# A change to a kernel

A Trainium2 kernel in raw Bass. Each change is traced through the code before it is run; then its result is given, and at the end why.

## The inputs

From the reference program:

~~~python
D_MODEL = 1024
BATCH = 1
SEQ = 512
DEPTH = 1
HEAD_DIM = 64
A_HEADS = 6
A_PATTERNS = ((128, 1), (512, 4), (2048, 16))
A_BLOCK = 128
B_HEADS = 4
B_KEY_DIM = 128
B_VAL_DIM = 64
B_CHUNK = 64
C_HEADS = 6
C_BLOCK = 256
C_TOPK = 3
C_QCHUNK = 32
N_BUCKETS = 32
MAX_DISTANCE = 2048
D_FF = 2816
CONV_WIDTH = 3
PLE_DIM = 256
EPS = 1e-6
NEG_BIG = -1e30
A_WIDTH = A_HEADS * HEAD_DIM
B_QK_WIDTH = B_HEADS * B_KEY_DIM
B_V_WIDTH = B_HEADS * B_VAL_DIM
C_WIDTH = C_HEADS * HEAD_DIM
MIX_WIDTH = A_WIDTH + B_V_WIDTH + C_WIDTH
IN_SPLIT_SIZES = (A_WIDTH, A_WIDTH, A_WIDTH, B_QK_WIDTH, B_QK_WIDTH, B_V_WIDTH, B_V_WIDTH, C_WIDTH, C_WIDTH, C_WIDTH)
IN_WIDTH = sum(IN_SPLIT_SIZES)
kernel_name = 'hybrid_dilated_hgrn2_moba_convffn'
_drawn_inputs = setup_inputs
def setup_inputs(seed: int = 0) -> dict:
    key = jax.random.key(seed)
    ks = jax.random.split(key, 17)
    f32 = jnp.float32
    def nrm(k, shape, scale):
        return jax.random.normal(k, shape, f32) * scale
    def gain(k, shape):
        return 1.0 + 0.02 * jax.random.normal(k, shape, f32)
    return {
        'x': nrm(ks[0], (BATCH, SEQ, D_MODEL), 1.0),
        'p': nrm(ks[1], (DEPTH, BATCH, SEQ, PLE_DIM), 1.0),
        'rel_bias': nrm(ks[2], (A_HEADS + C_HEADS, N_BUCKETS), 0.5),
        'norm_mix': gain(ks[3], (DEPTH, D_MODEL)),
        'w_in': nrm(ks[4], (DEPTH, D_MODEL, IN_WIDTH), D_MODEL ** -0.5),
        'w_out': nrm(ks[5], (DEPTH, MIX_WIDTH, D_MODEL), MIX_WIDTH ** -0.5),
        'lower_bounds': nrm(ks[6], (DEPTH, B_QK_WIDTH), 0.1),
        'hgrn_gnorm': gain(ks[7], (DEPTH, B_VAL_DIM)),
        'norm_ffn': gain(ks[8], (DEPTH, D_MODEL)),
        'w_up': nrm(ks[9], (DEPTH, D_MODEL, 2 * D_FF), D_MODEL ** -0.5),
        'conv_w': nrm(ks[10], (DEPTH, CONV_WIDTH, 2 * D_FF), CONV_WIDTH ** -0.5),
        'conv_b': nrm(ks[11], (DEPTH, 2 * D_FF), 0.01),
        'w_down': nrm(ks[12], (DEPTH, D_FF, D_MODEL), D_FF ** -0.5),
        'norm_ple': gain(ks[13], (DEPTH, D_MODEL)),
        'w_pe': nrm(ks[14], (DEPTH, PLE_DIM, D_MODEL), PLE_DIM ** -0.5),
        'w_pg': nrm(ks[15], (DEPTH, D_MODEL, D_MODEL), D_MODEL ** -0.5),
        'norm_final': gain(ks[16], (D_MODEL,)),
    }
def setup_inputs(seed=0):
    import zlib
    import numpy as np
    out = dict(_drawn_inputs(seed))
    spreads = {}
    factors = {'norm_mix': 6.067,
     'hgrn_gnorm': 8.0,
     'norm_ffn': 15.294,
     'conv_b': 29.46,
     'norm_ple': 200.0,
     'norm_final': 23.335,
     'w_pg': 22.928,
     'p': 8.0,
     'w_pe': 8.0}
    for name, (base, spread) in spreads.items():
        noise = np.random.default_rng([zlib.crc32(name.encode()), seed]).standard_normal(out[name].shape)
        drawn = base * np.exp(spread * noise) if base else spread * noise
        out[name] = __import__('jax').numpy.asarray(drawn.astype(out[name].dtype))
    for name, factor in factors.items():
        out[name] = (out[name] * factor).astype(out[name].dtype)
    return out
~~~

## The kernel

This version passes the check below. Parts that the changes do not touch are left out, as marked.

~~~python
from contextlib import ExitStack
import numpy as np
import concourse.bass as bass
from concourse import mybir
ALU = mybir.AluOpType
ACT = mybir.ActivationFunctionType
F32 = mybir.dt.float32
F32R = mybir.dt.float32r
I32 = mybir.dt.int32
P = 128
SEQ = 512
D = 1024
KT = D // P
TT = SEQ // P
HEAD = 64
FF = 2816
FT = FF // P
# ... lines 18 to 21 left out
HEADS = 12
PAIRS = HEADS // 2
B_HEADS = 4
LEVELS = 9
MASKED_LEVELS = 6
HALF_LEVEL = 7
TABLE = SEQ + P
LOG_FLOOR = float(np.log(1e-30))
# ... lines 30 to 78 left out
UP_PAIRS = UP_ROUND // 2
UP_ROUNDS = (2 * FT - UP_PEELED) // UP_ROUND
assert UP_PEELED + UP_ROUNDS * UP_ROUND == 2 * FT
RAW = 3
SPLIT = 3
# ... lines 84 to 94 stand in the diff
def tick_places(slot):
    return {PROJ - 1: (4, 5, 6, 7), PROJ: (1, 3, 4, 6), PROJ + 1: (0, 1, 2, 3)}.get(slot, (1, 3, 5, 7))
LAST_VALUES = 4
def values_place(slot):
    return 2
# ... lines 100 to 108 left out
def rel_bucket(d):
# ... lines 110 to 113 left out
    return min(N_BUCKETS - 1, exact + int(np.log(d / exact) / np.log(MAX_DISTANCE / exact) * (N_BUCKETS - exact)))
def shape_constants():
    square = np.concatenate([np.eye(P), np.ones((P, P)), np.kron(np.eye(2), np.ones((HEAD, HEAD))), np.eye(P)[::-1]], 1)
    onehot = np.zeros((N_BUCKETS, TABLE))
    extra = np.full((HEADS, TABLE), NEG_BIG)
    for j in range(TABLE):
        d = SEQ - 1 - j
        onehot[rel_bucket(d), j] = 1
        if d >= 0:
            seen = (d <= 128) + (d % 4 == 0) + (d % 16 == 0)
# ... lines 124 to 130 stand in the diff
        masks.append((j // (2 * s) == i // (2 * s)) & (j % (2 * s) < s) & (i % (2 * s) >= s))
    return {
        "c_square": square.astype(np.float32),
        "c_onehot": onehot.astype(np.float32),
        "c_extra": extra.astype(np.float32),
        "c_masks": np.concatenate(masks, 1).astype(np.int32),
    }
def build(nc, a, out):
    bias_dram = nc.dram_tensor("bias_table", [HEADS, TABLE], F32, kind="Internal").ap()
    with ExitStack() as ctx:
        def sb(name, shape, dt=F32, stack=ctx):
            return stack.enter_context(nc.sbuf_tensor(name, shape, dt))
        def sem(name):
            return ctx.enter_context(nc.semaphore(name))
# ... lines 145 to 151 left out
        ident, ones, half_ones, flip = (square[:, i * P:(i + 1) * P] for i in range(4))
# ... lines 153 to 159 left out
        stat_bits = sb("stat_bits", [P, 2, TT], I32)
        parts = sb("parts", [P, TT, KT])
        mixing = ExitStack()
        q_both = sb("q_both", [P, 3, 2, SEQ], F32R, mixing)
        k_both = sb("k_both", [P, 3, 2, SEQ], F32R, mixing)
        k_lo = sb("k_lo", [P, 3, SEQ], F32R, mixing)
# ... lines 166 to 188 stand in the diff
        mixing.close()
        setup = ExitStack()
        sb("under_setup", [P, 68 * 1024 // 4], F32, setup)
        x_rows = sb("x_rows", [P, TT, D], F32, setup)
        vec_rows = sb("vec_rows", [4 * KT + 1, P], F32, setup)
# ... lines 194 to 211 left out
        banks = [ctx.enter_context(nc.psum_tensor(f"bank{i}", [P, 512], F32)) for i in range(8)]
        acc, score, turned, outs = banks[0:2], banks[2:4], banks[4:6], banks[6:8]
        PE_BANK = (2, 3, 6, 7)
        HALF_BANKS = ((banks[3], banks[7]), (banks[4], banks[5]))
        raw_full = [sem(f"raw_full{i}") for i in range(RAW)]
        whi_ready, wlo_ready, unit_done = sem("whi_ready"), sem("wlo_ready"), sem("unit_done")
        acc_taken = sem("acc_taken")
        ident_in, square_in, masks_in, vec_in, conv_in, table_in = (
            sem(s) for s in ("ident_in", "square_in", "masks_in", "vec_in", "conv_in", "table_in"))
        x_in = [sem(f"x_in{t}") for t in range(TT)]
        filled = sem("filled")
        vec_turned, vec_ready, conv_turned, conv_ready = (
            sem(s) for s in ("vec_turned", "vec_ready", "conv_turned", "conv_ready"))
        x_kept_dve, x_kept_act = sem("x_kept_dve"), sem("x_kept_act")
        table_sum, table_ready, table_out = sem("table_sum"), sem("table_ready"), sem("table_out")
        x_turned, x_ready, sq_ready, sumsq_ready = (sem(s) for s in ("x_turned", "x_ready", "sq_ready", "sumsq_ready"))
        h_hi_ready, h_lo_ready = sem("h_hi_ready"), sem("h_lo_ready")
        rows_squared, newton, diag_ready, row_spread, r_ready = (
            sem(s) for s in ("rows_squared", "newton", "diag_ready", "row_spread", "r_ready"))
# ... lines 231 to 238 stand in the diff
        q_hi_ready, q_ready, k_hi_ready, k_ready = (sem(s) for s in ("q_hi_ready", "q_ready", "k_hi_ready", "k_ready"))
        bias_in = [sem("bias_in0"), sem("bias_in1")]
        scored, logits, exped, inverted, normed = (sem(s) for s in ("scored", "logits", "exped", "inverted", "normed"))
        probs_turned, probs_t_ready, weighted = (sem(s) for s in ("probs_turned", "probs_t_ready", "weighted"))
        mix_hi_ready, mix_ready = sem("mix_hi_ready"), sem("mix_ready")
        tap2_ready, tap1_ready, tap0_ready, silu_ready, prod_ready = (
            sem(s) for s in ("tap2_ready", "tap1_ready", "tap0_ready", "silu_ready", "prod_ready"))
        act_hi_ready, act_ready = sem("act_hi_ready"), sem("act_ready")
        p_in, p_turned, p_hi_ready, p_ready = (sem(s) for s in ("p_in", "p_turned", "p_hi_ready", "p_ready"))
        pe_done, pe_kept, sig_ready, gated = sem("pe_done"), sem("pe_kept"), sem("sig_ready"), sem("gated")
        gain_in, y_turned, y_kept, y_squared = (sem(s) for s in ("gain_in", "y_turned", "y_kept", "y_squared"))
        half_done, half_taken, half_sig, half_gated, half_x, half_turned, half_kept = (
            sem(s) for s in ("half_done", "half_taken", "half_sig", "half_gated", "half_x", "half_turned", "half_kept"))
        mean_sum, mean_ready, y_ln, y_guess, y_rstd = (
            sem(s) for s in ("mean_sum", "mean_ready", "y_ln", "y_guess", "y_rstd"))
        y_dve, y_act, stored = (sem(s) for s in ("y_dve", "y_act", "stored"))
        block = ctx.enter_context(nc.Block())
        GROUP_OF = {g[2]: i for i, g in enumerate(GROUPS)}
        GROUP_AT = {(g[0], g[1]): i for i, g in enumerate(GROUPS)}
        def wait_taken(eng, group, rnd=0):
            kind, index, _ = GROUPS[group]
            if kind == "x":
# ... lines 261 to 269 stand in the diff
            return sum(ticks_before_values(u + 1) <= m for u in V_UNITS)
        w_dram = {name: a[name][0] for name in ("w_in", "w_out", "w_up", "w_down", "w_pe", "w_pg")}
        @block.sync
        def _(sp):
            def load_unit(u, rnd=0):
# ... lines 275 to 277 left out
                src = w_dram[name][k0 * P:(k0 + nk) * P, bass.ds(rnd * (UP_PAIRS * P) + c0, ncol)]\
# ... lines 279 to 294 left out
            sp.dma_start(masks[:, :], a["c_masks"]).then_inc(masks_in, 16)
# ... lines 296 to 314 left out
        def _(pe):
            def products(bank, slot, k, nc_cols, c, x_hi, x_lo, first, last):
                at = k * nc_cols + c
                hi, lo = w_hi[:, slot, at:at + P], w_lo[:, slot, at:at + P]
                pe.matmul(bank, hi, x_hi, start=first, stop=False)
                pe.matmul(bank, hi, x_lo, start=False, stop=False)
                return pe.matmul(bank, lo, x_hi, start=False, stop=last)
# ... lines 322 to 327 left out
            def sum_squares(stage):
                pe.wait_ge(sumsq_ready, KT * stage)
                pe.matmul(turned[0][:, :], ones, sumsq[:, :], start=True, stop=True).then_inc(squares_summed, 1)
            def spread_row():
                pe.wait_ge(diag_ready, 1)
                pe.matmul(turned[1][:, :], ones, scratch[:, 0, :], start=True, stop=True).then_inc(row_spread, 1)
            def b_round(n):
                level, pair = n // 2, n % 2
                if n < 2:
# ... lines 337 to 384 stand in the diff
                wait_taken(pe, GROUP_OF[unit])
                steps_turned = ticks_before_values(unit + 1) - TURN_LAG
                if steps_turned > 0:
                    pe.wait_ge(probs_t_ready, min(steps_turned, STEPS))
                if g:
                    pe.wait_ge(v_ready, g)
                for t in range(TT):
                    mm = pe.transpose(turned[0][:, t * P:(t + 1) * P], v_t[:, t * P:(t + 1) * P], ident)
                mm.then_inc(v_turned, 1)
            def step_score(n):
# ... lines 395 to 401 left out
                keys, hh, queries = (i + 1) * P, head % 2, slice(i * P, (i + 1) * P)
                rows = slice(hh * HEAD, (hh + 1) * HEAD)
                pe.matmul(score[n % 2][:, 0:keys], q_both[:, pair % 3, hh, queries], k_both[:, pair % 3, hh, 0:keys],
                          start=True, stop=False)
                pe.matmul(score[n % 2][:, 0:keys], q_both[rows, pair % 3, hh, queries], k_lo[rows, pair % 3, 0:keys],
                          start=False, stop=True).then_inc(scored, 1)
            def step_turn(n):
# ... lines 409 to 415 left out
                for b in range(tile_of(n) + 1):
                    mm = pe.transpose(turned[n % 2][:, b * P:(b + 1) * P], probs[:, n % PROBS, b * P:(b + 1) * P], flip)
                mm.then_inc(probs_turned, 1)
            def step_values(n):
                head, i = n // TT, tile_of(n)
                pair, rows = head // 2, slice((head % 2) * HEAD, (head % 2 + 1) * HEAD)
# ... lines 422 to 428 left out
                for jb in range(i + 1):
                    mm = pe.matmul(outs[pair % 2][rows, i * P:(i + 1) * P], v_tok[:, pair % 3, jb, rows],
# ... lines 431 to 460 left out
            for t in range(TT):
# ... lines 462 to 465 left out
                for f in range(KT):
                    bank = banks[(2, 3, 6, 7)[t % 2 * 2 + f // 4]]
                    mm = pe.transpose(bank[:, f % 4 * P:(f % 4 + 1) * P], x_rows[:, t, f * P:(f + 1) * P], ident)
# ... lines 469 to 474 left out
            def turn_conv():
                pe.wait_ge(conv_in, 16 * 2)
                pe.wait_ge(vec_ready, 1)
                for c in range(4):
                    mm = pe.transpose(banks[4][:, c * 2 * FT:(c + 1) * 2 * FT], conv_rows[:, c, :], ident[0:2 * FT, 0:2 * FT])
# ... lines 480 to 485 left out
            for u in range(PROJ):
                begin_unit(u, GROUP_OF[u])
                for k in range(KT):
# ... lines 489 to 497 left out
                    mm = products(acc[u % 2][:, :], u % SPLIT, k, P, 0, h_hi[:, k, :], h_lo[:, k, :], k == 0, k == KT - 1)
# ... lines 499 to 506 left out
            for u in range(PROJ, UP):
                early = u < PROJ + 2
                begin_unit(u, GROUP_OF[u])
                for k in range(KT - 1 if early else KT):
# ... lines 511 to 514 left out
                    mm = products(acc[u % 2][:, :], u % SPLIT, k, P, 0, *mixed(k), k == 0, k == KT - 1)
# ... lines 516 to 523 left out
            def up_unit(u, rnd=0):
                group = GROUP_OF[u]
                begin_unit(u, group, rnd)
                for k in range(KT):
# ... lines 528 to 531 left out
                    mm = products(acc[group % 2][:, :], u % SPLIT, k, P, 0, h_hi[:, k, :], h_lo[:, k, :], k == 0, k == KT - 1)
# ... lines 533 to 538 left out
            for u in range(DOWN, PE_UNITS):
# ... lines 540 to 545 left out
                for k in range(nk):
                    if f == 0:
                        pe.wait_ge(act_ready, k0 + k + 1)
                    mm = products(acc[group % 2][:, :], u % SPLIT, k, P, 0, act_hi[:, k0 + k, :], act_lo[:, k0 + k, :],
                                  k0 + k == 0, k0 + k == FT - 1)
                mm.then_inc(unit_done, 1)
                if u == DOWN + 8:
                    pe.wait_ge(p_in, 16)
                    for c in range(2):
                        for t in range(TT):
                            mm = pe.transpose(turned[c][:, t * P:(t + 1) * P], p_rows[:, t, c * P:(c + 1) * P], ident)
                    mm.then_inc(p_turned, 1)
            for u in range(PE_UNITS, PG):
# ... lines 559 to 561 left out
                for c in range(4):
# ... lines 563 to 565 left out
                    for k in range(2):
                        mm = products(banks[PE_BANK[f % 4]][:, :], u % SPLIT, k, 512, c * P, p_hi[:, k, :], p_lo[:, k, :], k == 0, k == 1)
# ... lines 568 to 570 left out
            def turn_result(f):
# ... lines 572 to 574 left out
                for t in range(TT):
                    mm = pe.transpose(banks[(2, 3, 6)[f % 3]][:, t * P:(t + 1) * P], x_t[:, f, t * P:(t + 1) * P], ident)
                mm.then_inc(y_turned, 1)
            for f in range(KT - 1):
                u, group = PG + f, GROUP_AT["ple", f]
                begin_unit(u, group)
                for k in range(KT):
# ... lines 582 to 585 left out
                    mm = products(acc[group % 2][:, :], u % SPLIT, k, P, 0, h_hi[:, k, :], h_lo[:, k, :], k == 0, k == KT - 1)
                mm.then_inc(unit_done, 1)
            def turn_half(h):
                pe.wait_ge(half_x, h + 1)
                for bank in HALF_BANKS[h]:
                    for t in (2 * h, 2 * h + 1):
                        mm = pe.transpose(bank[:, t * P:(t + 1) * P], x_t[:, KT - 1, t * P:(t + 1) * P], ident)
# ... lines 593 to 595 left out
            for h in range(2):
                half = slice(h * SEQ // 2, (h + 1) * SEQ // 2)
                if h:
                    wait_taken(pe, group - 1)
                for k in range(KT):
                    mm = products(acc[(group + h) % 2][:, half], u % SPLIT, k, P, 0, h_hi[:, k, half], h_lo[:, k, half],
# ... lines 602 to 610 left out
        def _(act):
# ... lines 612 to 648 left out
            def take(group, rnd=0):
# ... lines 650 to 668 left out
                elif kind == "bq":
                    wait_taken(act, group)
                    part = b_q[:, i // 2, (i % 2) * SEQ:(i % 2 + 1) * SEQ]
                    act.activation(part, part, ACT.Silu).then_inc(bq_ready, 1)
                elif kind in ("gate", "value"):
# ... lines 674 to 682 left out
                    col = bass.ds(rnd * UP_PAIRS + c, 1)
# ... lines 684 to 688 left out
                elif kind == "ple":
                    wait_taken(act, group)
                    act.activation(conv_g[:, i % 3, :], conv_g[:, i % 3, :], ACT.Sigmoid).then_inc(sig_ready, 1)
            def split_piece(slot, n):
# ... lines 693 to 699 left out
                own = slice(n * HEAD, (n + 1) * HEAD)
                if kind == "q":
                    act.activation(q_both[own, i % 3, n, :], scratch[own, 0, :], ACT.Copy).then_inc(q_hi_ready, 1)
                else:
                    act.activation(k_both[own, i % 3, n, :], scratch[own, 1, :], ACT.Copy).then_inc(k_hi_ready, 1)
            def key_of(h):
# ... lines 706 to 728 stand in the diff
                act.activation(r, v, ACT.Ln).then_inc(b_ln, 1)
                act.wait_ge(b_ln, pair + 1)
                act.activation(r, r, ACT.Exp, scale=-0.5).then_inc(b_rstd, 1)
            def square_block(f, bank, tiles):
                if f:
                    act.wait_ge(y_squared, TT * f)
                for t in tiles:
                    cols = slice(t * P, (t + 1) * P)
                    act.activation(scratch[:, 2, cols], bank[:, cols], ACT.Square, accum_out=parts[:, t, f:f + 1])\
# ... lines 738 to 743 left out
            def step_exp(n):
                keys = (tile_of(n) + 1) * P
                act.wait_ge(logits, n + 1)
                act.activation(probs[:, n % PROBS, 0:keys], probs[:, n % PROBS, 0:keys], ACT.Exp, scale=-1.0,
                               bias=row_min[:, n:n + 1], accum_out=row_sum[:, n:n + 1]).then_inc(exped, 1)
            def step_keep(n):
                keys = (tile_of(n) + 1) * P
                act.wait_ge(probs_turned, n + 1)
                if n >= 4:
                    act.wait_ge(weighted, n - 3)
                act.activation(probs_t[:, n % 4, 0:keys], turned[n % 2][:, 0:keys], ACT.Copy).then_inc(probs_t_ready, 1)
            def bias_of(pair):
# ... lines 756 to 766 stand in the diff
                    b_square(0)
                    b_square(1)
                for i, m in enumerate(ticks_in(slot)):
                    if m % (2 * TT) == 0 and 2 * TT <= m < (PAIRS - 1) * 2 * TT:
# ... lines 771 to 776 left out
                    if slot == B_OUT_SLOT + 1 and i in (1, 2):
# ... lines 778 to 780 left out
                if ROUND_SLOT <= slot < PROJ - 1:
                    for n in range(len(rounds_in(slot) or ticks_in(slot)), 2):
                        split_piece(slot, n)
            def square_rows(t):
# ... lines 785 to 787 left out
                act.activation(scratch[:, 2:4, :].rearrange("p a n -> p (a n)"), x_rows[:, t, :], ACT.Square,
# ... lines 789 to 806 left out
            act.wait_ge(filled, 1)
            def beside_unit(u):
# ... lines 809 to 824 left out
                if u == 1:
                    spread()
                if u == PE_UNITS + 1:
                    root(2)
# ... lines 829 to 837 stand in the diff
                    act.activation(conv_cols[:, :, :], banks[4][:, 0:8 * FT].rearrange("p (c b) -> p c b", c=4),
                                   ACT.Copy).then_inc(conv_ready, 1)
                if u == 6:
                    act.wait_ge(table_ready, 2)
                    act.dma_start(bias_dram, table[:, :]).then_inc(table_out, 16)
                if u <= PROJ and not beside:
                    mixers(u)
                if u == DOWN + 10:
                    act.wait_ge(p_turned, 1)
                    for c in range(2):
                        act.activation(p_hi[:, c, :], turned[c][:, :], ACT.Copy).then_inc(p_hi_ready, 1)
                if PE_UNITS <= u < PG:
                    for c in range(4):
# ... lines 851 to 855 left out
                        act.activation(pe_out[:, f, :], banks[PE_BANK[f % 4]][:, :], ACT.Copy).then_inc(pe_kept, 1)
# ... lines 857 to 866 left out
            def sigmoid_half(h):
                half = conv_g[:, (KT - 1) % 3, h * SEQ // 2:(h + 1) * SEQ // 2]
# ... lines 869 to 896 left out
        def _(dve):
# ... lines 898 to 927 left out
            def diagonal():
                to = scratch[:, 0, :].rearrange("p (t c) -> p t c", t=TT)
# ... lines 930 to 944 left out
            def take(group, rnd=0):
                kind, i, unit = GROUPS[group]
                bank = acc[group % 2]
# ... lines 948 to 962 left out
                elif kind == "q":
                    if i:
                        dve.wait_ge(q_ready, 2 * i)
                    queries, r_back = (bass.AP(tensor=t.tensor, offset=t.offset + P - 1, ap=[[SEQ, P], [P, TT], [-1, P]])
                                       for t in (bank[:, :], r_row[:, :]))
                    dve.scalar_tensor_tensor(out=scratch[:, 0, :].rearrange("p (t q) -> p t q", t=TT), in0=queries,
                                             scalar=-SCALE, in1=r_back, op0=ALU.mult, op1=ALU.mult).then_inc(acc_taken, 1)
                elif kind == "k":
                    if i:
                        dve.wait_ge(k_ready, 4 * i)
                    times_r(scratch[:, 1, :], bank[:, :]).then_inc(acc_taken, 1)
                elif kind == "x":
                    dve.tensor_tensor(x_t[:, i % KT, :], bank[:, :], x_t[:, i % KT, :], ALU.add).then_inc(x_ready, 1)
                elif kind in ("gate", "value"):
# ... lines 977 to 979 left out
                    times_r(scratch[:, n % 3, :], bank[:, :]).then_inc(acc_taken, 1)
                elif kind == "ple":
                    if i >= 3:
                        dve.wait_ge(x_ready, 2 * KT + i - 2)
                    times_r(conv_g[:, i % 3, :], bank[:, :]).then_inc(acc_taken, 1)
            def use(group, rnd=0):
                kind, i, unit = GROUPS[group]
                if kind == "x":
                    lo_x(i // KT, i % KT)
                elif kind == "z":
                    z, log1p = scratch[:, i % 2, :], scratch[:, 2 + i % 2, :]
                    part = slice((i % 2) * SEQ, (i % 2 + 1) * SEQ)
# ... lines 992 to 1001 stand in the diff
                    dst = (conv_g if kind == "gate" else conv_v)[:, i % 3, :]
                    n = 2 * i + (kind == "value")
                    u = scratch[:, n % 3, :]
                    col = bass.ds(rnd * UP_PAIRS + c, 1)
                    dve.wait_ge(tap2_ready, rnd * UP_ROUND + (n + 1))
                    dve.scalar_tensor_tensor(out=dst[:, 1:SEQ], in0=u[:, 0:SEQ - 1], scalar=conv_cols[:, 1, col],
                                             in1=dst[:, 1:SEQ], op0=ALU.mult, op1=ALU.add).then_inc(tap1_ready, 1)
                    dve.wait_ge(tap1_ready, rnd * UP_ROUND + (n + 1))
                    dve.scalar_tensor_tensor(out=dst[:, 2:SEQ], in0=u[:, 0:SEQ - 2], scalar=conv_cols[:, 0, col],
                                             in1=dst[:, 2:SEQ], op0=ALU.mult, op1=ALU.add).then_inc(tap0_ready, 1)
            def split_piece(slot, hh):
                kind, i, _ = GROUPS[GROUP_OF[slot - 1]]
                own, other = (slice(h * HEAD, (h + 1) * HEAD) for h in (hh, 1 - hh))
                if kind == "q" and 0 <= hh < 2:
                    dve.wait_ge(q_hi_ready, 2 * i + hh + 1)
                    dve.tensor_tensor(q_both[other, i % 3, hh, :], scratch[own, 0, :],
                                      q_both[own, i % 3, hh, :].bitcast(F32), ALU.subtract).then_inc(q_ready, 1)
                elif kind == "k" and 0 <= hh < 2:
                    dve.wait_ge(k_hi_ready, 2 * i + hh + 1)
                    dve.tensor_copy(k_both[other, i % 3, hh, :], k_both[own, i % 3, hh, :].bitcast(F32)).then_inc(k_ready, 1)
                    dve.tensor_tensor(k_lo[own, i % 3, :], scratch[own, 1, :], k_both[own, i % 3, hh, :].bitcast(F32),
                                      ALU.subtract).then_inc(k_ready, 1)
            def add_gated(f):
# ... lines 1025 to 1027 left out
                dve.tensor_tensor(g, g, pe_out[:, f, :], ALU.mult).then_inc(gated, 1)
                dve.wait_ge(gated, f + 1)
                dve.tensor_tensor(x_t[:, f, :], x_t[:, f, :], g, ALU.add).then_inc(x_ready, 1)
            def keep_result(f):
                dve.wait_ge(y_turned, f + 1)
                cols = slice(f * P, (f + 1) * P)
                dve.tensor_tensor(y_rows[:, :, cols], banks[(2, 3, 6)[f % 3]][:, :].rearrange("p (t c) -> p t c", t=TT),
                                  gain_row[:, cols].rearrange("p (o c) -> p o c", o=1).to_broadcast([P, TT, P]), ALU.mult)\
                   .then_inc(y_kept, 1)
            def split_act(j, rnd=0):
                count, value = rnd * UP_PAIRS + (j + 1), conv_v[:, j % 3, :]
                hi, lo = (t[:, bass.ds(rnd * UP_PAIRS + j, 1), :].rearrange("p o n -> p (o n)") for t in (act_hi, act_lo))
                dve.wait_ge(prod_ready, count)
                dve.tensor_copy(hi, value).then_inc(act_hi_ready, 1)
                dve.wait_ge(act_hi_ready, count)
# ... lines 1043 to 1083 stand in the diff
                dve.tensor_tensor(c, c, r, ALU.mult).then_inc(b_newton, 1)
                dve.wait_ge(b_newton, 3 * pair + 2)
                dve.scalar_tensor_tensor(out=v, in0=c, scalar=-3.0, in1=r, op0=ALU.add, op1=ALU.mult).then_inc(b_newton, 1)
                dve.wait_ge(b_newton, 3 * pair + 3)
                t = scratch[:, 2 + pair, :]
                dve.scalar_tensor_tensor(out=t, in0=outs[pair][:, :], scalar=vec_cols[:, 4 * KT:4 * KT + 1], in1=v,
                                         op0=ALU.mult, op1=ALU.mult).then_inc(b_normed, 1)
            def b_mix(pair):
# ... lines 1092 to 1094 left out
                dve.tensor_tensor(t, t, b_gate[:, pair, :], ALU.mult).then_inc(b_gated, 1)
# ... lines 1096 to 1099 left out
            def keep_values(unit):
# ... lines 1101 to 1104 left out
                to = b_v[:, g, :, :] if g < 2 else v_tok[:, (g - 2) % 3, :, :]
                dve.tensor_copy(to, turned[0][:, :].rearrange("p (t c) -> p t c", t=TT)).then_inc(v_ready, 1)
            def step_logits(n):
                head, i = n // TT, tile_of(n)
                pair, keys = head // 2, (i + 1) * P
# ... lines 1110 to 1126 left out
            def mixers(slot):
# ... lines 1128 to 1132 left out
                first = ticks_in(slot)[0] if slot in TICK_SLOTS else 0
# ... lines 1134 to 1223 left out
            def take_half(h):
                half, f = slice(h * SEQ // 2, (h + 1) * SEQ // 2), KT - 1
# ... lines 1226 to 1228 left out
            def gate_half(h):
                half, f = slice(h * SEQ // 2, (h + 1) * SEQ // 2), KT - 1
# ... lines 1231 to 1235 left out
            def keep_half(h):
                tiles, cols = slice(2 * h, 2 * h + 2), slice((KT - 1) * P, KT * P)
# ... lines 1238 to 1242 left out
            def mean_half(h):
# ... lines 1244 to 1248 left out
                dve.tensor_scalar(stat[:, 1, tiles], stat[:, 0, tiles], 1.0 / D, EPS, ALU.mult, ALU.add).then_inc(mean_ready, 1)
            def root_half(h):
                y, v, guess, t = (stat[:, n, 2 * h:2 * h + 2] for n in range(4))
                dve.wait_ge(y_guess, h + 1)
                dve.tensor_tensor(t, v, guess, ALU.mult).then_inc(y_rstd, 1)
                dve.wait_ge(y_rstd, 3 * h + 1)
                dve.scalar_tensor_tensor(out=t, in0=t, scalar=-0.5, in1=guess, op0=ALU.mult, op1=ALU.mult).then_inc(y_rstd, 1)
                dve.wait_ge(y_rstd, 3 * h + 2)
                dve.scalar_tensor_tensor(out=y, in0=t, scalar=1.5, in1=guess, op0=ALU.add, op1=ALU.mult).then_inc(y_rstd, 1)
            def scale_half(h):
                dve.wait_ge(half_kept, h + 1)
                dve.wait_ge(y_rstd, 3 * (h + 1))
                dve.tensor_scalar(y_rows[:, 2 * h, :], y_rows[:, 2 * h, :], stat[:, 0, 2 * h:2 * h + 1], None, ALU.mult)\
# ... lines 1262 to 1272 left out
            mean_half(1)
            root_half(1)
            scale_half(1)
        @block.gpsimd
# ... lines 1277 to 1297 stand in the diff
                pool.tensor_scalar(probs[:, n % PROBS, 0:keys], probs[:, n % PROBS, 0:keys], row_inv[:, n:n + 1], None, ALU.mult)\
                    .then_inc(normed, 1)
            for f in range(1, KT):
                add_squares(0, f)
            def multiply(j, rnd=0):
                pool.wait_ge(silu_ready, rnd * UP_PAIRS + (j + 1))
                pool.wait_ge(tap0_ready, rnd * UP_ROUND + (2 * j + 2))
                pool.tensor_tensor(conv_v[:, j % 3, :], conv_g[:, j % 3, :], conv_v[:, j % 3, :], ALU.mult).then_inc(prod_ready, 1)
# ... lines 1306 to 1314 left out
def kernel(**inputs):
# ... lines 1316 to 1318 left out
    arrays = {f"in_{name}": np.ascontiguousarray(inputs[name]) for name in _INS}
# ... lines 1320 to 1325 left out
~~~

## The check

Each version is built for the chip and then run in the instruction-level simulator with its race detector on. The run must end, and the outputs must be finite and agree with the reference within bounds. A version can fail by a data race, a semaphore race, a deadlock, NaN or inf, wrong values, a read of memory that it has not written, or a refusal by the build. The simulator fills memory that was never written with NaN and refuses most reads of bytes that still belong to an earlier tile.

## Change 1, to the kernel above

~~~diff
--- before.py
+++ after.py
@@ -84,11 +84,16 @@
 TURN_LAG, VALUE_LAG = 4, 5
 PROBS = 5
 V_UNITS = [g[2] for g in GROUPS if g[0] == "v"]
-ROUND_SLOT = 10
+ROUND_SLOT, ROUND_SLOTS = 9, 9
 ROUNDS = 2 * (LEVELS + 1)
 def rounds_in(slot):
-    return [n for n in range(ROUNDS) if ROUND_SLOT + n * 2 // 5 == slot]
-B_OUT_SLOT = ROUND_SLOT + ROUNDS * 2 // 5
+    return [n for n in range(ROUNDS) if ROUND_SLOT + n * ROUND_SLOTS // ROUNDS == slot]
+def fills_of(n):
+    return [n] if n // 2 < LEVELS else [2 * n - 2 * LEVELS, 2 * n - 2 * LEVELS + 1]
+def kept_after(fill):
+    return fill + 1 + min(max(fill - 2 * HALF_LEVEL + 1, 0), 2)
+FILLS = 2 * LEVELS + 4
+B_OUT_SLOT = ROUND_SLOT + ROUND_SLOTS
 STEPS = HEADS * TT
 TICKS = STEPS + TURN_LAG
 TICK_SLOTS = range(B_OUT_SLOT + 1, B_OUT_SLOT + 1 + TICKS // TT)
@@ -124,7 +129,7 @@
             if seen:
                 extra[:6, j] = np.log(seen)
             extra[6:, j] = 0
-    j, i = np.arange(P)[:, None], np.arange(P)[None, :]
+    j, i = np.arange(P)[:, None] % HEAD, np.arange(HEAD)[None, :]
     masks = [j == i]
     for level in range(MASKED_LEVELS):
         s = 1 << level
@@ -166,23 +171,25 @@
         v_tok = sb("v_tok", [P, 3, TT, P], F32, mixing)
         v_t = sumsq
         hgrn = ExitStack()
-        b_fwd = sb("b_fwd", [P, 2, 1024], F32, hgrn)
-        b_kin = sb("b_kin", [P, 2, 1024], F32, hgrn)
-        b_q = sb("b_q", [P, 2, 1024], F32, hgrn)
-        b_bwd = sb("b_bwd", [P, 2, 1024], F32, hgrn)
-        b_qk = sb("b_qk", [P, 2, 1024], F32, hgrn)
+        b_f = sb("b_f", [P, 2, 1024], F32, hgrn)
+        b_tot = sb("b_tot", [P, 2, 1024], F32, hgrn)
+        b_kq = sb("b_kq", [P, 2, 2, 1024], F32, hgrn)
+        b_kin, b_q = b_kq[:, 0, :, :], b_kq[:, 1, :, :]
         b_att = sb("b_att", [P, B_HEADS, 10 * P], F32, hgrn)
+        b_chunk = sb("b_chunk", [P, 2, 2 * TT, HEAD], F32, hgrn)
         b_v = sb("b_v", [P, 2, TT, P], F32, hgrn)
         b_gate = sb("b_gate", [P, 2, SEQ], F32, hgrn)
-        masks = sb("masks", [P, (MASKED_LEVELS + 1) * P], I32, hgrn)
+        masks = sb("masks", [P, (MASKED_LEVELS + 1) * HEAD], I32, hgrn)
         hgrn.close()
+        mix_a_hi = sb("mix_a_hi", [P, PAIRS, SEQ], F32R, mixing)
+        mix_a_lo = sb("mix_a_lo", [P, PAIRS, SEQ], F32R, mixing)
         bias = sb("bias", [P, 2, 2, SEQ], F32, mixing)
         probs = sb("probs", [P, PROBS, SEQ], F32, mixing)
         probs_t = sb("probs_t", [P, 4, SEQ], F32, mixing)
-        mix_a_hi = sb("mix_a_hi", [P, PAIRS, SEQ], F32R, mixing)
-        mix_a_lo = sb("mix_a_lo", [P, PAIRS, SEQ], F32R, mixing)
+        sb("beside_probs", [P, SEQ], F32, mixing)
         mix_b_hi = sb("mix_b_hi", [P, 2, SEQ], F32R, mixing)
         mix_b_lo = sb("mix_b_lo", [P, 2, SEQ], F32R, mixing)
+        sb("under_gate", [P, 2, SEQ], F32, mixing)
         row_sum = sb("row_sum", [P, STEPS], F32, mixing)
         row_min = sb("row_min", [P, STEPS], F32, mixing)
         row_inv = sb("row_inv", [P, STEPS], F32, mixing)
@@ -231,8 +238,9 @@
         squares_summed, root_chain, root_ready = sem("squares_summed"), sem("root_chain"), sem("root_ready")
         v_turned, v_ready = sem("v_turned"), sem("v_ready")
         z_chain, kin_arg, log_f, g_ready, kin_ready = (sem(s) for s in ("z_chain", "kin_arg", "log_f", "g_ready", "kin_ready"))
+        f_ready, tot_ready, corner_zero = sem("f_ready"), sem("tot_ready"), sem("corner_zero")
         gate_ready, bq_ready = sem("gate_ready"), sem("bq_ready")
-        decay_ready, qk_ready, sums_ready = sem("decay_ready"), sem("qk_ready"), sem("sums_ready")
+        qk_ready, b_spread = sem("qk_ready"), sem("b_spread")
         b_scored, b_kept, b_out, b_squared = (sem(s) for s in ("b_scored", "b_kept", "b_out", "b_squared"))
         b_summed, b_var, b_ln, b_rstd, b_newton = (sem(s) for s in ("b_summed", "b_var", "b_ln", "b_rstd", "b_newton"))
         b_normed, b_gated, b_hi_ready, b_mixed = (sem(s) for s in ("b_normed", "b_gated", "b_hi_ready", "b_mixed"))
@@ -261,9 +269,14 @@
                 eng.wait_ge(x_ready, index - KT + 1)
             else:
                 eng.wait_ge(acc_taken, rnd * UP_ROUND + sum(g[0] != "x" for g in GROUPS[:group + 1]))
-        def halves(tile, pair, s):
-            v = tile[:, pair, :].rearrange("p (b t) -> p b t", t=2 * s)
-            return v[:, :, 0:s], v[:, :, s:2 * s]
+        def tot_at(level):
+            return 1024 - (2048 >> level)
+        def tot_of(level, pair, to):
+            t = b_f if level == 0 else b_tot
+            first = pair * 1024 + (0 if level == 0 else tot_at(level))
+            return bass.AP(tensor=t[:, 0, :].tensor, offset=t[:, 0, :].offset + first + to[0], ap=[[2048, P], *to[1]])
+        def kq_of(pair, to):
+            return bass.AP(tensor=b_kq[:, 0, 0, :].tensor, offset=b_kq[:, 0, 0, :].offset + pair * 1024, ap=[[4096, P], *to])
         ATT_AT = {(b, b): b for b in range(TT)}
         ATT_AT.update({(0, 1): 4, (2, 3): 5, (0, 2): 6, (0, 3): 7, (1, 2): 8, (1, 3): 9})
         def values_before_tick(m):
@@ -337,48 +350,56 @@
                     pe.wait_ge(bq_ready, B_HEADS)
                     pe.wait_ge(kin_ready, B_HEADS)
                 else:
-                    pe.wait_ge(qk_ready, 2 * (n - 1))
-                for hh in range(2):
-                    use = 2 * n + hh
-                    if use >= 2:
-                        pe.wait_ge(b_kept, use - 1)
-                    bank, at = score[hh], hh * SEQ
-                    keys, queries = (b_kin, b_q) if level == 0 else (b_qk, b_qk)
-                    if level == HALF_LEVEL:
-                        for b in range(TT):
-                            first = at + b * P
-                            mm = pe.matmul(bank[0:P // 2, b * P // 2:(b + 1) * P // 2],
-                                           keys[:, pair, first:first + P // 2], queries[:, pair, first + P // 2:first + P],
+                    pe.wait_ge(qk_ready, n - 1)
+                fills = fills_of(n)
+                keys, queries = b_kin[:, pair, :], b_q[:, pair, :]
+                if fills[-1] >= 2:
+                    pe.wait_ge(b_kept, kept_after(fills[-1] - 2))
+                bank = score[fills[0] % 2]
+                if level <= MASKED_LEVELS:
+                    for c in range(2 * TT):
+                        for half in range(2):
+                            at = (2 * c + half) * HEAD
+                            mm = pe.matmul(bank[half * HEAD:(half + 1) * HEAD, c * HEAD:(c + 1) * HEAD],
+                                           keys[:, at:at + HEAD], queries[:, at:at + HEAD], start=True, stop=True)
+                elif level == HALF_LEVEL:
+                    for b in range(TT):
+                        for hh in range(2):
+                            at = hh * SEQ + b * P
+                            mm = pe.matmul(bank[hh * HEAD:(hh + 1) * HEAD, b * HEAD:(b + 1) * HEAD],
+                                           keys[:, at:at + HEAD], queries[:, at + HEAD:at + P], start=True, stop=True)
+                elif level == HALF_LEVEL + 1:
+                    for c in range(TT):
+                        at = 2 * c * P
+                        mm = pe.matmul(bank[:, c * P:(c + 1) * P], keys[:, at:at + P], queries[:, at + P:at + 2 * P],
+                                       start=True, stop=True)
+                else:
+                    for hh, fill in enumerate(fills):
+                        at = hh * SEQ
+                        for jb in range(2):
+                            mm = pe.matmul(score[fill % 2][:, 2 * jb * P:2 * (jb + 1) * P],
+                                           keys[:, at + jb * P:at + (jb + 1) * P], queries[:, at + 2 * P:at + 4 * P],
                                            start=True, stop=True)
-                        mm.then_inc(b_scored, 1)
-                        continue
-                    if level <= MASKED_LEVELS:
-                        places = [(b, b, 1, b) for b in range(TT)]
-                    elif level == HALF_LEVEL + 1:
-                        places = [(0, 1, 1, 0), (2, 3, 1, 1)]
-                    else:
-                        places = [(0, 2, 2, 0), (1, 2, 2, 2)]
-                    for jb, ib, nb, to in places:
-                        mm = pe.matmul(bank[:, to * P:(to + nb) * P],
-                                       keys[:, pair, at + jb * P:at + (jb + 1) * P],
-                                       queries[:, pair, at + ib * P:at + (ib + nb) * P],
-                                       start=True, stop=True)
-                    mm.then_inc(b_scored, 1)
+                        if hh == 0:
+                            mm.then_inc(b_scored, 1)
+                mm.then_inc(b_scored, 1)
             def b_values(pair):
-                pe.wait_ge(b_kept, 2 * ROUNDS)
+                pe.wait_ge(b_kept, kept_after(FILLS - 1))
+                pe.wait_ge(b_spread, 4)
+                pe.wait_ge(corner_zero, 1)
                 pe.wait_ge(v_ready, pair + 1)
-                for hh in range(2):
-                    rows = slice(hh * HEAD, (hh + 1) * HEAD)
-                    for ib in range(TT):
-                        for jb in range(ib + 1):
-                            at = ATT_AT[jb, ib] * P
+                for ib in range(TT):
+                    for jb in range(ib + 1):
+                        at = ATT_AT[jb, ib] * P
+                        for hh in range(2):
+                            rows = slice(hh * HEAD, (hh + 1) * HEAD)
                             mm = pe.matmul(outs[pair][rows, ib * P:(ib + 1) * P], b_v[:, pair, jb, rows],
                                            b_att[:, 2 * pair + hh, at:at + P], start=(jb == 0), stop=(jb == ib))
                 mm.then_inc(b_out, 1)
             def b_norm_sum(pair):
                 pe.wait_ge(b_squared, pair + 1)
                 pe.wait_ge(v_ready, sum(u + 1 <= B_OUT_SLOT for u in V_UNITS))
-                pe.matmul(turned[1 - pair][:, :], half_ones, b_bwd[:, pair, SEQ:2 * SEQ], start=True, stop=True)\
+                pe.matmul(turned[1 - pair][:, :], half_ones, b_f[:, pair, SEQ:2 * SEQ], start=True, stop=True)\
                   .then_inc(b_summed, 1)
             def turn_values(unit):
                 g = V_UNITS.index(unit)
@@ -706,23 +727,22 @@
                 act.wait_ge(kin_arg, h + 1)
                 part = b_kin[:, h // 2, (h % 2) * SEQ:(h % 2 + 1) * SEQ]
                 act.activation(part, part, ACT.Exp, scale=-1.0).then_inc(kin_ready, 1)
-            def decays(n):
-                level, pair = n // 2, n % 2
-                if n < 4:
-                    act.wait_ge(g_ready, B_HEADS)
-                    act.wait_ge(filled, 2)
-                else:
-                    act.wait_ge(sums_ready, 2 * (n - 3))
-                    act.wait_ge(b_scored, 2 * (n - 1))
-                s = 1 << (level - 1)
-                to, back, ahead = halves(b_qk, pair, s), halves(b_bwd, pair, s)[0], halves(b_fwd, pair, s)[1]
-                act.activation(to[0], back, ACT.Exp).then_inc(decay_ready, 1)
-                act.activation(to[1], ahead, ACT.Exp).then_inc(decay_ready, 1)
+            def forget_of(h):
+                act.wait_ge(g_ready, h + 1)
+                part = b_f[:, h // 2, (h % 2) * SEQ:(h % 2 + 1) * SEQ]
+                act.activation(part, part, ACT.Exp).then_inc(f_ready, 1)
+            def spread_chunks(pair):
+                act.wait_ge(b_kept, kept_after(2 * MASKED_LEVELS + pair))
+                for half in range(2):
+                    rows, cols = slice(half * HEAD, (half + 1) * HEAD), slice(half * HEAD, (half + 1) * HEAD)
+                    to = b_att[rows, 2 * pair:2 * pair + 2, 0:TT * P].rearrange("p h (b i) -> p h b i", b=TT)[:, :, :, cols]
+                    act.activation(to, b_chunk[rows, pair, :, :].rearrange("p (h b) i -> p h b i", h=2), ACT.Copy)\
+                       .then_inc(b_spread, 1)
             def b_square(pair):
                 act.wait_ge(b_out, pair + 1)
-                act.activation(b_bwd[:, pair, SEQ:2 * SEQ], outs[pair][:, :], ACT.Square).then_inc(b_squared, 1)
+                act.activation(b_f[:, pair, SEQ:2 * SEQ], outs[pair][:, :], ACT.Square).then_inc(b_squared, 1)
             def b_rstd_of(pair):
-                v, r = b_qk[:, pair, 0:SEQ], b_qk[:, pair, SEQ:2 * SEQ]
+                v, r = b_tot[:, pair, 0:SEQ], b_tot[:, pair, SEQ:2 * SEQ]
                 act.wait_ge(b_summed, pair + 1)
                 act.activation(v, turned[1 - pair][:, :], ACT.Identity, bias=eps_col[:, :], scale=1.0 / HEAD).then_inc(b_var, 1)
                 act.wait_ge(b_var, pair + 1)
@@ -756,11 +776,11 @@
                 return bass.AP(tensor=bias_dram.tensor, offset=2 * pair * TABLE, ap=[[1, P], [TABLE, 2], [1, SEQ]])
             def mixers(slot):
                 for i, n in enumerate(rounds_in(slot)):
-                    if 2 <= n + 1 < ROUNDS:
-                        decays(n + 1)
                     split_piece(slot, i)
+                    if n // 2 == HALF_LEVEL:
+                        spread_chunks(n % 2)
                 if slot == B_OUT_SLOT:
-                    act.wait_ge(b_kept, 2 * ROUNDS)
+                    act.wait_ge(b_kept, kept_after(FILLS - 1))
                     act.wait_ge(table_out, 16)
                     load_bias(0)
                     load_bias(1)
@@ -829,9 +849,10 @@
                     act.preload_act_table(ACT.Sigmoid)
                 if 2 <= u < 2 + B_HEADS:
                     key_of(u - 2)
+                    forget_of(u - 2)
                 if kind not in (None, "x"):
                     take(GROUP_OF[u - 1])
-                if u == ROUND_SLOT:
+                if u == ROUND_SLOT + 1:
                     act.preload_act_table_set("natural_log_exp_and_others")
                 if u == 3:
                     act.wait_ge(conv_turned, 1)
@@ -992,10 +1013,10 @@
                     dve.wait_ge(z_chain, 3 * i + 3)
                     dve.scalar_tensor_tensor(out=b_kin[:, i // 2, part], in0=z, scalar=0.0, in1=log1p,
                                              op0=ALU.max, op1=ALU.add).then_inc(kin_arg, 1)
-                    dve.scalar_tensor_tensor(out=b_fwd[:, i // 2, part], in0=z, scalar=0.0, in1=log1p,
+                    dve.scalar_tensor_tensor(out=b_f[:, i // 2, part], in0=z, scalar=0.0, in1=log1p,
                                              op0=ALU.min, op1=ALU.subtract).then_inc(log_f, 1)
                     dve.wait_ge(log_f, i + 1)
-                    dve.tensor_scalar(b_fwd[:, i // 2, part], b_fwd[:, i // 2, part], LOG_FLOOR, None, ALU.max)\
+                    dve.tensor_scalar(b_f[:, i // 2, part], b_f[:, i // 2, part], LOG_FLOOR, None, ALU.max)\
                        .then_inc(g_ready, 1)
                 elif kind in ("gate", "value"):
                     c = i if kind == "gate" else FT + i
@@ -1043,41 +1064,52 @@
                 dve.tensor_tensor(lo, value, hi.bitcast(F32), ALU.subtract).then_inc(act_ready, 1)
             def decayed(n):
                 level, pair = n // 2, n % 2
-                dve.wait_ge(decay_ready, 2 * (n - 1))
-                s = 1 << (level - 1)
-                to, q, k = halves(b_qk, pair, s), halves(b_q, pair, s)[1], halves(b_kin, pair, s)[0]
-                dve.tensor_tensor(to[1], to[1], q, ALU.mult).then_inc(qk_ready, 1)
-                dve.tensor_tensor(to[0], to[0], k, ALU.mult).then_inc(qk_ready, 1)
+                dve.wait_ge(b_scored, n - 1)
+                if level == 1:
+                    dve.wait_ge(f_ready, B_HEADS)
+                    ins = dve.tensor_tensor(b_q[:, pair, :], b_q[:, pair, :], b_f[:, pair, :], ALU.mult)
+                else:
+                    if level >= 3:
+                        dve.wait_ge(tot_ready, level - 2)
+                    s = 1 << (level - 2)
+                    if level < LEVELS:
+                        both = kq_of(pair, [[2048 + s, 2], [2 * s, 512 // s], [1, s]])
+                        total = tot_of(level - 2, pair, (1, [[-1, 2], [2, 512 // s], [0, s]]))
+                    else:
+                        both = kq_of(pair, [[2048 + 3 * s, 2], [SEQ, 2], [1, s]])
+                        total = tot_of(level - 2, pair, (1, [[1, 2], [4, 2], [0, s]]))
+                    ins = dve.tensor_tensor(both, both, total, ALU.mult)
+                ins.then_inc(qk_ready, 1)
             def keep_scores(n):
                 level, pair = n // 2, n % 2
-                for hh in range(2):
-                    use = 2 * n + hh
-                    att, bank = b_att[:, 2 * pair + hh, :], score[hh]
-                    dve.wait_ge(b_scored, use + 1)
+                for hh, fill in enumerate(fills_of(n)):
+                    bank = score[fill % 2]
+                    dve.wait_ge(b_scored, fill + 1)
                     if level <= MASKED_LEVELS:
-                        if use >= 4:
-                            dve.wait_ge(b_kept, use - 3)
+                        if fill >= 2:
+                            dve.wait_ge(b_kept, kept_after(fill - 2))
                         else:
                             dve.wait_ge(masks_in, 16)
                             dve.wait_ge(table_out, 16)
-                        mask = masks[:, level * P:(level + 1) * P].rearrange("p (o i) -> p o i", o=1).to_broadcast([P, TT, P])
-                        to = att[:, 0:TT * P].rearrange("p (b i) -> p b i", b=TT)
-                        new = bank[:, :].rearrange("p (b i) -> p b i", b=TT)
-                        if level == 0:
-                            ins = dve.tensor_tensor(to, new, mask, ALU.mult)
-                        else:
-                            ins = dve.copy_predicated(to, mask, new)
+                        mask = masks[:, level * HEAD:(level + 1) * HEAD].rearrange("p (o i) -> p o i", o=1)\
+                            .to_broadcast([P, 2 * TT, HEAD])
+                        to, new = b_chunk[:, pair, :, :], bank[:, :].rearrange("p (b i) -> p b i", b=2 * TT)
+                        ins = dve.tensor_tensor(to, new, mask, ALU.mult) if level == 0 else dve.copy_predicated(to, mask, new)
                     elif level == HALF_LEVEL:
-                        dve.wait_ge(b_kept, use - 3)
-                        ins = dve.tensor_copy(att[0:P // 2, 0:TT * P].rearrange("p (b i) -> p b i", b=TT)[:, :, P // 2:P],
-                                              bank[0:P // 2, 0:TT * P // 2].rearrange("p (b i) -> p b i", b=TT))
+                        for h in range(2):
+                            ins = dve.tensor_copy(
+                                b_att[0:HEAD, 2 * pair + h, 0:TT * P].rearrange("p (b i) -> p b i", b=TT)[:, :, HEAD:P],
+                                bank[h * HEAD:(h + 1) * HEAD, 0:TT * HEAD].rearrange("p (b i) -> p b i", b=TT))
+                            if h == 0:
+                                ins.then_inc(b_kept, 1)
                     elif level == HALF_LEVEL + 1:
-                        ins = dve.tensor_copy(att[:, 4 * P:6 * P], bank[:, 0:2 * P])
+                        ins = dve.tensor_copy(b_att[:, 2 * pair:2 * pair + 2, 4 * P:6 * P],
+                                              bank[:, :].rearrange("p (h i) -> p h i", h=2))
                     else:
-                        ins = dve.tensor_copy(att[:, 6 * P:10 * P], bank[:, :])
+                        ins = dve.tensor_copy(b_att[:, 2 * pair + hh, 6 * P:10 * P], bank[:, :])
                     ins.then_inc(b_kept, 1)
             def b_norm(pair):
-                v, r, c = b_qk[:, pair, 0:SEQ], b_qk[:, pair, SEQ:2 * SEQ], b_bwd[:, pair, 0:SEQ]
+                v, r, c = b_tot[:, pair, 0:SEQ], b_tot[:, pair, SEQ:2 * SEQ], b_f[:, pair, 0:SEQ]
                 dve.wait_ge(b_rstd, pair + 1)
                 dve.tensor_tensor(c, v, r, ALU.mult).then_inc(b_newton, 1)
                 dve.wait_ge(b_newton, 3 * pair + 1)
@@ -1277,21 +1309,25 @@
         def _(pool):
             pool.memset(eps_col[:, :], EPS).then_inc(filled, 1)
             pool.wait_ge(filled, 1)
-            pool.memset(b_bwd[:, :, :], 0.0).then_inc(filled, 1)
-            pool.wait_ge(filled, 2)
             def add_squares(stage, f):
                 pool.wait_ge(sq_ready, (KT - 1) * stage + f)
                 pool.wait_ge(sumsq_ready, KT * stage + f)
                 pool.tensor_tensor(sumsq[:, :], sumsq[:, :], scratch[:, 2 + f % 2, :], ALU.add).then_inc(sumsq_ready, 1)
-            for n in range(2, ROUNDS - 2):
-                level, pair = n // 2, n % 2
-                s = 1 << (level - 1)
-                (fwd1, fwd2), back = halves(b_fwd, pair, s), halves(b_bwd, pair, s)[0]
-                like = [P, SEQ // s, s]
-                pool.wait_ge(decay_ready, 2 * (n - 1))
-                pool.tensor_tensor(back, back, fwd2[:, :, s - 1:s].to_broadcast(like), ALU.add).then_inc(sums_ready, 1)
-                pool.wait_ge(sums_ready, 2 * (n - 2) + 1)
-                pool.tensor_tensor(fwd2, fwd2, fwd1[:, :, s - 1:s].to_broadcast(like), ALU.add).then_inc(sums_ready, 1)
+            for level in range(1, LEVELS - 1):
+                size = 1024 >> level
+                parts_of = b_f[:, :, :] if level == 1 else b_tot[:, :, tot_at(level - 1):tot_at(level - 1) + 2 * size]
+                both = parts_of.rearrange("p a (b t) -> p a b t", t=2)
+                if level == 1:
+                    pool.wait_ge(f_ready, B_HEADS)
+                else:
+                    pool.wait_ge(tot_ready, level - 1)
+                pool.tensor_tensor(b_tot[:, :, tot_at(level):tot_at(level) + size], both[:, :, :, 0], both[:, :, :, 1], ALU.mult)\
+                    .then_inc(tot_ready, 1)
+            pool.wait_ge(tot_ready, LEVELS - 2)
+            pool.wait_ge(table_out, 16)
+            pool.memset(b_att[HEAD:P, :, 0:TT * P].rearrange("p h (b i) -> p h b i", b=TT)[:, :, :, 0:HEAD], 0.0)\
+                .then_inc(corner_zero, 1)
+            pool.wait_ge(corner_zero, 1)
             for n in range(STEPS):
                 keys = (tile_of(n) + 1) * P
                 pool.wait_ge(inverted, n + 1)
~~~

### Trace

1. Hunks in order.
 - Constants: `ROUND_SLOT` 10→9, `ROUND_SLOTS` 9, `fills_of`, `kept_after`, `FILLS`.
 - Masks: 64 wide.
 - SBUF: `b_f`, `b_tot`, `b_kq`, `b_chunk` new; `bias`, `probs`, `probs_t`, `mix_a_*` reordered; pads `beside_probs`, `under_gate`.
 - Semaphores: `f_ready`, `tot_ready`, `corner_zero`, `b_spread` in; `decay_ready`, `sums_ready` out.
 - Helpers `tot_at`, `tot_of`, `kq_of`.
 - PE: `b_round`, `b_values`, `b_norm_sum`.
 - ACT: `forget_of`, `spread_chunks`, `b_square`, `b_rstd_of`, `mixers`, preload slot.
 - DVE: `b_f` in z, `decayed`, `keep_scores`, `b_norm`.
 - Pool: product tree, corner memset; `b_bwd` memset gone.

2. Schedule. `9 + n*9//20` gives n=0,1,2 in slot 9; 3,4 in 10; 9,10,11 in 13; 14,15 in 15; 18,19 in 17. `B_OUT_SLOT` = 18, as before (10+8). Three rounds per slot occurred before too, and DVE `split_piece` guards `0 <= hh < 2`.

3. Is `bq_ready` reachable in slot 9? Round 0 waits for `B_HEADS` = 4. ACT takes unit 8 before `mixers(9)`, so every bq unit up to 8 is served. A bq unit at 9 would block PE. `GROUPS` is left out; the preload staying at slot 10 fits a last Sigmoid or Silu at unit 9, of unknown kind. Nothing printed shows a cycle; a residual risk remains.

4. Algebra. Level 1 multiplies all q by f, right for neighbour pairs. Level 2 has s=1: k starts at 0 with step 2, q at 2048+1; totals start at index 1 with outer step -1, so k[0] gets f[1] and q[1] gets f[0]. Level 8: s=64, count 8, totals of level 6. Level 9: s=128, k block 0 of each head and q block 3 (offset 2048+384); totals start 1, outer step +1, head step 4, so k gets tot[1], q gets tot[2]. Blocks 1 and 2 already reach the 256 border. Correct.

5. Totals. `tot_at(1)`=0 with size 512, `tot_at(2)`=512 with 256, `tot_at(7)`=1008 with 8. Level 2 reads 0:512. Level 9 reads 1009, 1010, 1013, 1014, all written. Pool increments `tot_ready` seven times; DVE level 3 waits 1, level 9 waits 7. `b_f` is complete through `f_ready` 4, each after its `g_ready`. The floor keeps f positive; an underflow to zero produces no NaN.

6. In-place hazard on `b_kq`. `decayed(n)` waits `b_scored` n-1. Rounds below 18 add one each, so round n-2, the last reader of that pair, is done; n=19 needs 18, which rounds 0..17 supply. That round had waited `qk_ready` n-3, which includes `decayed(n-2)`, so the DVE read-after-write is ordered too. PE's wait n-1 matches one increment for each of 2..n.

7. Fill counts. Fills 0..13 add one keep each. `kept_after(14)`=16, `(15)`=18, `(16)`=19, `(21)`=24. The DVE code adds two at level 7 and one elsewhere: 14, 16, 18, 19, 20, then 24 after four level-9 keeps. Round 18 owns fills 18,19 and waits for fill 17; round 19 waits for fill 19. `b_scored` ends at 22. PE writes score[1] while DVE may read score[0]: separate banks.

8. Score placement. c=h*4+b, half selects a 64 chunk at (2c+half)*64, landing in partitions half*64. The mask uses j%64. Level 0 writes all of `b_chunk`, so `copy_predicated` meets no unwritten bytes; fill n waits for n-2. Level 7 copies head h from partitions 64h into rows 0:64, columns 64:128 of each block. Level 8 order c=0..3 matches heads 0,0,1,1 and slots 4,5. Level 9 fills 6,7,8,9, matching `ATT_AT`.

9. Does every byte of the diagonal blocks have a writer? Rows and columns of the same half come from `spread_chunks` (after `kept_after(12+pair)`), the upper corner from level 7, the lower from Pool's zero. ACT adds four `b_spread`, Pool one `corner_zero`; `b_values` waits for 4, 1 and 24. Interleaved columns are disjoint bytes.

10. `b_values` now keeps both heads' groups open. They write partitions 0:64 and 64:128 of one bank. The Trainium skill's PSUM page makes the clear per bank and quadrant, so neither start touches the other's bits; a later ib starts only after the preceding one is finished.

11. Operand rules. `both` and `total` have three free dims, the negative step is small, and both inputs start at partition 0. The ACT spread and Pool memset also have three free dims. Pool touches SBUF only.

12. Layout from the `hgrn` base in KiB: b_f 0-8, b_tot 8-16, b_kin 16-24, b_q 24-32, b_att 32-52, b_chunk 52-56, b_v 56-60, b_gate 60-64, masks 64-65.75. Mixing: mix_a_hi 0-12, mix_a_lo 12-24, bias 24-32, probs 32-42, probs_t 42-50, pad to 52, mix_b_hi 52-56, mix_b_lo 56-60, pad to 64, rows to 64.56. The top falls from 71.5.

13. `probs` now lies over `b_att`, formerly over `b_kin`. Can DVE's first logits overwrite what `b_values` reads? Ticks begin in slot 19, scores precede logits, and the `b_values` matmuls belong to slot 18 (ACT squares both there). The skill's tensor page has matmuls completing in program order, so the `scored` increment follows those reads. `bias` over `b_q` waits for all keeps. mix_b_lo pair p covers exactly b_v pair p, finished at `b_out`. `mix_a_lo` pair 0 covers `b_tot` of pair 1, used by `b_norm`; its writer is unseen, but it needs the weighted result of heads 0 and 1, ticks after slot 19.

14. Setup area starts 68 above the mixing base, 32 above `hgrn`: `x_rows` at 32-48 and the small tensors after it. DVE's first `b_chunk` writes wait for `table_out`; Pool's memset waits for it and for totals, which need normalised x. ACT waits `conv_turned` at slot 3, before issuing the table DMA at 6. `b_gate` and `masks` moved down 4; the setup sizes are left out, so that end cannot be summed. No printed overlap arises.

15. Removed waits: `filled` 2 guarded only the vanished `b_bwd` zero in printed lines. The old decay waits go with `b_qk`. `b_f` squares and `b_tot` statistics are written after `b_out`, behind all totals reads.

16. Forecast: no certain fault. The riskiest new access is `probs` over `b_att`, closed by `.then_inc(scored, 1)` behind `b_values` on PE. Unseen unit order and setup extent leave some chance of deadlock or race; a pass is expected.

Verdict before the run: it passes the check (chance of passing: 77 in 100).

### Result

The version passed the check. It also gave the right result on a Trainium2 chip.

## Why change 1 passed

A near version failed with a data race:

~~~text
RaceCondition: Serialization hazard (Pool instruction with Q7 core 4 writing SBUF partitions 64-79 then Pool instruction with Q7 core 0 writing SBUF partitions 64-79): the earlier instruction is Pool instruction #13 and engine Pool is only synchronized with Pool instructions through #12 when the current instruction issues; two Q7 cores both reading, or both writing, the same 16 SBUF partitions at the same time can corrupt data and hang the Pool engine (seen on trn2 hardware). Make the Pool engine wait for the earlier instruction's completion before it issues the current one.
Earlier instruction:
[cut]
~~~

From that version to this one:

~~~diff
--- before.py
+++ after.py
@@ -1324,7 +1324,9 @@
                 pool.tensor_tensor(b_tot[:, :, tot_at(level):tot_at(level) + size], both[:, :, :, 0], both[:, :, :, 1], ALU.mult)\
                     .then_inc(tot_ready, 1)
+            pool.wait_ge(tot_ready, LEVELS - 2)
             pool.wait_ge(table_out, 16)
             pool.memset(b_att[HEAD:P, :, 0:TT * P].rearrange("p h (b i) -> p h b i", b=TT)[:, :, :, 0:HEAD], 0.0)\
                 .then_inc(corner_zero, 1)
+            pool.wait_ge(corner_zero, 1)
             for n in range(STEPS):
                 keys = (tile_of(n) + 1) * P
~~~

It holds because Pool waits for its own results wherever the partition-to-core map changes. The rule comes from the message and the settled map: Q7 cores count from the operand's start partition. Two of them must not read, or both write, the same 16 partitions at once, so Pool must wait for completion first.

The products in `for level in range(1, LEVELS - 1)` start at partition 0, so core 4 writes 64-79. The corner `pool.memset(b_att[HEAD:P, ...` starts at 64, so core 0 writes 64-79. That is the order the message names. Inside the loop, each trip waits only for the previous one, and the seventh product is followed by no such wait. `pool.wait_ge(table_out, 16)` orders a DMA, not Pool. The pair is therefore the last product and the memset. `pool.wait_ge(tot_ready, LEVELS - 2)`, value 7, closes it. The differing bytes (`b_tot`, `b_att`) do not help.

After the memset the map changes back for the `probs` multiply. `pool.wait_ge(corner_zero, 1)` orders that pair directly. The chain from PE's `corner_zero` wait through `scored` to `inverted` may already order it, but PE's issue order is partly left out. No run of a version lacking only this wait is shown.

The trace in hindsight. Steps 5 to 8 carry the result: seven `tot_ready` increments, 22 `b_scored` and 24 keeps recount correctly. Step 13 closes the reuse of `b_att` by `probs`.

The gap is in steps 11 and 14. Step 11 treats the memset as an operand matter ("Pool touches SBUF only"). Step 14 uses its wait on totals only for the overlap with `x_rows`. Neither compares start partition 64 with the neighbouring products at 0, which is the near version's fault.

Step 3 rests on the left-out `GROUPS`, step 14 on left-out setup sizes, and step 13 on an unseen `mix_a_lo` writer. The pass settles those doubts for the simulator, and the chip run gave the right result.

To carry over. When a Pool instruction is added whose operand starts at a different partition from its Pool neighbours, map the Q7 cores from each start and find a completion wait on both sides, even if the tensors are disjoint.
